# A change to a kernel

A Trainium2 kernel in Tile. Each change is traced through the code before it is run; then its result is given, and at the end why.

## The inputs

From the reference program:

~~~python
D_MODEL = 1024
BATCH = 1
SEQ = 256
DEPTH = 2
HEAD_DIM = 64
ATTN_SCALE = HEAD_DIM ** -0.5
SWA_HEADS = D_MODEL // 128
SWA_KV_HEADS = SWA_HEADS // 4
SWA_GROUP = SWA_HEADS // SWA_KV_HEADS
SWA_WINDOW = 128
SWA_BLOCK = 128
SC_WIDTH = D_MODEL // 2
SC_KSIZE = 3
MOBA_HEADS = D_MODEL // 128
MOBA_BLOCK = 256
MOBA_TOPK = 3
MOBA_QCHUNK = 32
N_ALIBI_HEADS = SWA_HEADS + MOBA_HEADS
FFN_HIDDEN = -(-8 * D_MODEL // (3 * 256)) * 256
ALPHA = (2 * DEPTH) ** 0.25
BETA = (8 * DEPTH) ** -0.25
LN_EPS = 1e-5
A_Q = SWA_HEADS * HEAD_DIM
A_KV = SWA_KV_HEADS * HEAD_DIM
C_QKV = MOBA_HEADS * HEAD_DIM
PROJ_SIZES = (A_Q, A_KV, A_KV,
              SC_WIDTH, SC_WIDTH, SC_WIDTH,
              C_QKV, C_QKV, C_QKV,
              D_MODEL, D_MODEL, D_MODEL)
PROJ_SPLITS = tuple(int(s) for s in np.cumsum(PROJ_SIZES)[:-1])
PROJ_WIDTH = int(sum(PROJ_SIZES))
CTX_LEN = 256
GRID_W = 64
EPS = 1e-6
HALF = 0.5
D_FF = 2816
N_ADA = 9
CONV_CH = 384
CONV_K = 31
N_HEADS = 8
def setup_inputs(seed=0):
    out = dict(first_inputs(seed))
    for name, value in second_inputs(seed + 1).items():
        if name != "x":
            out[name + "_2"] = value
    return out
def setup_inputs(seed=0):
    import zlib
    import numpy as np
    out = dict(_drawn_inputs(seed))
    spreads = {}
    factors = {'attn_sinks': 8.0,
     'ctx_2': 4.66,
     'g_ffn1_2': 8.0,
     'g_mix_2': 8.0,
     'b_dw_2': 32.433,
     'ln_g_conv_2': 46.503,
     'ln_b_conv_2': 51.507,
     'b_pw_conv_2': 32.049,
     'g_qnorm_2': 8.0,
     'w_uq_2': 2.749,
     'g_kvnorm_2': 8.0,
     'b_fourier_2': 31.445,
     'b_bgate_2': 24.105,
     'g_ffn2_2': 8.0,
     'g_final_2': 7.764}
    for name, (base, spread) in spreads.items():
        noise = np.random.default_rng([zlib.crc32(name.encode()), seed]).standard_normal(out[name].shape)
        drawn = base * np.exp(spread * noise) if base else spread * noise
        out[name] = jnp.asarray(drawn.astype(out[name].dtype))
    for name, factor in factors.items():
        out[name] = (out[name] * factor).astype(out[name].dtype)
    return out
~~~

## The kernel

This version passes the check below. Parts that the changes do not touch are left out, as marked.

~~~python
import numpy as np
import concourse.bass as bass
import concourse.tile as tile
from concourse import mybir
from concourse.masks import make_identity
F32 = mybir.dt.float32
F32R = mybir.dt.float32r
BF16 = mybir.dt.bfloat16
I32 = mybir.dt.int32
AF = mybir.ActivationFunctionType
ALU = mybir.AluOpType
AX = mybir.AxisListType
PSUM = bass.MemoryType.PSUM
P = 128
D = 1024
KD = D // P
T = 256
DEPTH = 2
# ... lines 19 to 26 stand in the diff
W1_G2 = [C_K, C_K + 1, C_Q + 2, C_K + 2, C_Q + 3, C_K + 3]
Z_A, Z_G, Z_CQ, Z_CKV, Z_KR, Z_F = 0, 3, 6, 9, 11, 12
W2_G1 = [Z_CKV, Z_CKV + 1, Z_KR, Z_CQ, Z_CQ + 1, Z_CQ + 2, Z_G, Z_A]
W2_G2 = [Z_G + 1, Z_A + 1, Z_G + 2, Z_A + 2, Z_F, Z_F + 1, Z_F + 2, Z_F + 3]
def _tiles(w):
    k, m = w.shape
    return w.reshape(k // P, P, m // P, P).transpose(0, 2, 1, 3)
# ... lines 34 to 37 left out
def _km(t, ms, ks=None):
    ks = range(t.shape[0]) if ks is None else ks
    return np.stack([t[k, m] for k in ks for m in ms])
# ... lines 41 to 63 stand in the diff
    return w.reshape(k, m // 64, 64)[:, perm].reshape(k, m)
def _rope_perm():
    return np.array([8, 9, 10, 11, 12, 13, 14, 15, 0, 1, 2, 3, 4, 5, 6, 7,
                     24, 25, 26, 27, 28, 29, 30, 31, 16, 17, 18, 19, 20, 21, 22, 23])
# ... lines 68 to 73 stand in the diff
        t = _tiles(w)
        b = [_km(t, W1_G1), _mk(t, W1_G2), _km(t, range(C_V, C_V + 4))]
        b.append(_mk(t, [m + j for j in range(4) for m in (B_H, B_C, B_B)]))
        b.append(_mk(t, [g + m for m in range(KD) for g in (G_A, G_B, G_C)]))
        wa = i["w_branch_a"][l].reshape(8, 64, D)[PERM_HEADS].reshape(512, D)
# ... lines 79 to 85 stand in the diff
        w = i["w_in_2"][l]
        kr = w[:, 1408:1440]
        zero = np.zeros((D, 64), w.dtype)
        t = _tiles(np.concatenate([w[:, :1408], zero, kr, kr[:, rp], w[:, 1440:]], axis=1))
        ukv = i["w_ukv_2"][l].reshape(256, 8, 128)
        tk = _tiles(ukv[:, :, :64].reshape(256, 512))
        tv = _tiles(ukv[:, :, 64:].reshape(256, 512))
        uq = i["w_uq_2"][l].reshape(384, 8, 96)
        tq = _tiles(np.concatenate([uq, uq[:, :, 64:][:, :, rp]], axis=2).reshape(384, 1024))
        tb = _tiles(i["w_bgate_2"][l])
        tp, to, tf = _tiles(i["w_pw_conv_2"][l]), _tiles(i["w_o_mla_2"][l]), _tiles(i["w_fourier_2"][l])
        mix = [_km(t, W2_G1), _mk(t, W2_G2), _km(tv, range(4))]
        for hp in range(4):
            mix += [_mk(tk, [hp]), _mk(tq, [2 * hp, 2 * hp + 1])]
# ... lines 100 to 109 stand in the diff
    return _chunks(out)
def _cols(v):
    return v.reshape(-1, P).T
_VECS1 = ["ln1_g", "ln1_b", "ln2_g", "ln2_b"]
_VECS2 = ["b_ada_2", "g_ffn1_2", "g_mix_2", "g_ffn2_2", "b_dw_2", "ln_g_conv_2", "ln_b_conv_2", "b_pw_conv_2",
# ... lines 115 to 117 left out
    def add(name, a):
        nonlocal n
        parts.append(a)
        at[name] = (n, a.shape[1])
        n += a.shape[1]
# ... lines 123 to 129 left out
    return np.ascontiguousarray(np.concatenate(parts, axis=1)), at
# ... lines 131 to 133 left out
    dist = []
# ... lines 135 to 139 left out
    dist = np.concatenate(dist, axis=1).astype(np.float32)
# ... lines 141 to 146 left out
    rope = np.zeros((P, T), np.float32)
# ... lines 148 to 157 left out
class Weights:
    def __init__(self, kb, dram, ahead_split, ahead_load):
        self.kb, self.dram, self.n = kb, dram, dram.shape[0]
        self.loaded = self.split = self.pos = 0
        self.raw, self.parts = {}, {}
        self.ahead_split, self.ahead_load = ahead_split, ahead_load
    def load(self, upto):
        kb = self.kb
        while self.loaded < min(upto, self.n):
            c = self.loaded
            m = 1 if c < 2 else min(kb.CPD, self.n - c)
            raw = kb.sb.tile([P, kb.CPD, 1024], F32, tag="raw", bufs=kb.NRAW, name=f"raw{c}")
            self.last_load = kb.nc.sync.dma_start(raw[:, :m, :], self.dram[c:c + m].rearrange("c p f -> p c f"))
            for j in range(m):
                self.raw[c + j] = raw[:, j, :]
            self.loaded += m
    def do_split(self, upto):
        kb = self.kb
        while self.split < min(upto, self.n):
            c = self.split
            self.load(c + 1)
            raw = self.raw.pop(c)
# ... lines 180 to 186 stand in the diff
            self.split += 1
    def get(self):
        c = self.pos
        self.pos += 1
        self.load(c + 1 + self.ahead_load)
# ... lines 192 to 205 stand in the diff
        if not (isinstance(bias, float) and bias == 0.0):
            kw["bias"] = bias
        if not (isinstance(scale, float) and scale == 1.0):
# ... lines 209 to 215 stand in the diff
        self.nc.vector.scalar_tensor_tensor(out, a, s, b, op0, op1)
    def ts(self, out, a, s1, s2, op0, op1=None):
        if op1 is None:
            self.nc.vector.tensor_scalar(out, a, s1, None, op0)
        else:
            self.nc.vector.tensor_scalar(out, a, s1, s2, op0, op1)
# ... lines 222 to 227 stand in the diff
    def bank(self, tag, name):
        self.n += 1
        return self.ps.tile([P, 2, T], F32, tag=tag, bufs={"mm": 4, "at": 2}.get(tag, 1), name=f"{name}_{self.n}")
    def vec(self, name, l=0):
        a, n = self.vec_at[(name, l)]
        return self.vecs[:, a:a + n]
# ... lines 234 to 241 stand in the diff
    def finish(self, side):
        if side in self.sides:
            self.sides.remove(side)
        for _ in side:
            pass
    def wtile(self):
        if self.cur_i == 8:
            if self.cur is not None:
                self.tick()
            self.cur, self.cur_i = self.w.get(), 0
        i = self.cur_i
        self.cur_i += 1
        return self.cur[0][:, i, :], self.cur[1][:, i, :]
# ... lines 255 to 261 left out
    def mm3(self, out, a, b, start, stop):
        self.mm(out, a[0], b[0], start, False)
        self.mm(out, a[0], b[1], False, False)
        self.mm(out, a[1], b[0], False, stop)
    def split_pair(self, name, src, scale=1.0):
        hi = self.slot(name + "h", True)
        lo = self.slot(name + "l", True)
        self.split_into(hi, lo, src, scale)
        return hi, lo
    def split_into(self, hi, lo, src, scale=1.0):
        self.act(hi, src, AF.Copy, scale=scale)
        if scale == 1.0:
            self.tt(lo, src, hi.bitcast(F32), ALU.subtract)
        else:
            self.stt(lo, src, scale, hi.bitcast(F32), ALU.mult, ALU.subtract)
    def split_affine(self, hi, lo, src, bias):
        self.act(hi, src, AF.Identity, bias=bias)
        self.stt(lo, src, bias, hi.bitcast(F32), ALU.add, ALU.subtract)
    def linear(self, nm, xs, ks, done, first_outer=0, name="mm"):
# ... lines 281 to 303 left out
        for _ in range(3):
# ... lines 305 to 310 left out
        bank = self.bank(tag, "cs")
# ... lines 312 to 320 left out
    def setup(self):
        nc, sb = self.nc, self.sb
        a = self.aps
        self.w = Weights(self, a["w"], self.NSPLIT - 2, 4)
# ... lines 325 to 347 stand in the diff
        self.cpad = [sb.tile([P, T + 2], F32, name=f"cpad{j}") for j in range(2)]
        for j in range(2):
# ... lines 350 to 363 stand in the diff
                with self.tc.issue_after(self.w.last_load.ins):
                    self.nc.sync.dma_start(raw, self.aps["w_ada"][l, c])
                for s in range(2):
                    if s == 1 and l == DEPTH - 1 and c >= 40:
                        continue
                    junk = self.sb.tile([P, 1024], BF16, tag="junk", bufs=1, name=f"junk{l}_{c}_{s}")
                    with self.tc.issue_after(self.w.last_split.ins):
                        self.nc.vector.scalar_tensor_tensor(
# ... lines 372 to 403 stand in the diff
                gt = hg
            self.hgt[(s, i)] = gt
    def layer_vectors(self, l):
        hb = self.sb.tile([P, 24], F32, tag="hbg", name=f"hbg{l}")
        self.ts(hb, self.vec("b_bgate_2", l), 0.5, None, ALU.mult)
        self.hbg = hb
        wd = self.sb.tile([P, 93], F32, tag="wdw", name=f"wdw{l}")
        self.ts(wd, self.vec("w_dw_2", l), 0.5, None, ALU.mult)
        self.wdw = wd
        lb = self.sb.tile([P, 3], F32, tag="hlb", name=f"hlb{l}")
# ... lines 414 to 422 stand in the diff
            state = {}
            def done(i, bank, n):
                if i % 2 == 0:
                    state["t"] = self.slot(name + "m")
                self.ffn_act(name, bank, state["t"], i % 2)
                if i % 2 == 1:
                    hi, lo = self.split_pair(name + "mid", state["t"])
                    for j in range(2):
                        mid[hs[i - 1 + j]] = (hi[:, j, :], lo[:, j, :])
            self.linear(2 * len(hs), xs, range(KD), done, first_outer, name)
        def down(hs, last):
            def done(i, bank, n):
                for j in range(n):
                    add(2 * i + j, bank[:, j, :], last)
            self.linear(KD, mid, hs, done, 0, name + "d")
        g = [list(range(a, b)) for a, b in GROUPS]
        if outer == 4:
            gu(g[0], 8)
        else:
            gu(g[0][:2], 4)
            gu(g[0][2:], 4)
        gu(g[1])
        down(g[0], False)
        gu(g[2])
        down(g[1], False)
        gu(g[3])
        before_last()
        down(g[2], False)
        down(g[3], True)
# ... lines 452 to 461 stand in the diff
            self.mm3(f, w, tuple(p.rearrange("p a b -> p (a b)") for p in x), start, stop)
        def gu_outer(hs):
            ws = []
            ts = [self.slot(name + "m") for _ in hs]
            for s in (1, 0):
                banks = [self.bank("mm", name) for _ in hs]
                n = 0
                for k in range(KD):
                    x = tuple(p[:, s, :] for p in us[k])
                    for m in range(2 * len(hs)):
                        if s == 1:
                            ws.append(self.wtile())
                        self.mm3(banks[m // 2][:, m % 2, :], ws[n], x,
# ... lines 475 to 483 stand in the diff
            banks = [self.bank("mm", name) for _ in range(2 * len(hs))]
            for k in range(KD):
                for m in range(2 * len(hs)):
                    prod(banks[m], self.wtile(), us[k], k == 0, k == KD - 1)
            for i in range(len(hs)):
                act(hs, i, banks[2 * i], banks[2 * i + 1])
        def gu(hs):
            for i in range(len(hs)):
                b = [self.bank("mm", name) for _ in range(2)]
                for m in range(2):
                    for k in range(KD):
                        prod(b[m], self.wtile(), us[k], k == 0, k == KD - 1)
                act(hs, i, *b)
        def down(hs, last):
            apart = 5 if last else KD
# ... lines 499 to 520 left out
        gu(g[1])
        down(g[0], False)
        gu(g[2])
        down(g[1], False)
# ... lines 525 to 530 stand in the diff
        ln = self.ln
        d = ln["r"][m // 2][:, m % 2, :]
        if m == 6:
            ln["r67"] = self.slot("r67")
            ln["q67"] = self.slot("q67")
# ... lines 536 to 543 left out
        if m == 5:
            sb = self.bank("at", "lns")
# ... lines 546 to 564 left out
    def layer_norm_end(self, gname, bname, l, xs, last):
        ln = self.ln
# ... lines 567 to 571 left out
        self.stt(v, sq, 1.0 / D, d2, ALU.mult, ALU.add)
        y = self.rsqrt(v)
        b = self.bank("at", "lnb")
        self.spread(b[:, 1, :], dl)
        self.spread(b[:, 0, :], y)
# ... lines 577 to 583 stand in the diff
            self.stt(d, d, g[:, k:k + 1], b[:, 0, :], ALU.mult, ALU.mult)
            if xs is not None:
# ... lines 586 to 595 stand in the diff
        d = self.dist[:, kind, :]
        n = 8 * kind + h
# ... lines 598 to 651 left out
    def mixer1(self, l, xs, xa):
# ... lines 653 to 668 left out
        vs = [v_a[:, 0, b * P:(b + 1) * P] for b in range(2)]
# ... lines 670 to 685 left out
        banks = [self.bank("mm", "cv") for _ in range(2)]
# ... lines 687 to 708 left out
        st = {}
# ... lines 710 to 725 left out
        got = []
# ... lines 727 to 738 left out
        self.linear(24, xs, range(KD), gg, 0, "g")
# ... lines 740 to 745 stand in the diff
                ops[4 * b + k] = (y[0][k // 2][:, k % 2, :], y[1][k // 2][:, k % 2, :])
        ms, parts = [], []
        cur = {}
        def br(i, bank):
# ... lines 750 to 752 left out
            while len(parts) >= 3:
# ... lines 754 to 761 left out
                if m % 2 == 1:
                    hi, lo = self.split_pair("mg", cur["t"], 0.5)
# ... lines 764 to 776 left out
        self.linear(KD, ms, range(KD), wo, 0, "wo")
# ... lines 778 to 784 stand in the diff
            t = self.slot("xa")
            self.nc.gpsimd.tensor_scalar(t, self.xs_raw[j], ALPHA, None, ALU.mult)
            xa.append(t)
        self.xs_raw = None
# ... lines 789 to 795 stand in the diff
                if last:
                    self.layer_norm_add(m, psum, x)
# ... lines 798 to 808 stand in the diff
    def rms_add(self, s, h, last=False):
        r = self.rms[s]
        q = self.slot("sq")
        self.act(q[:, 0, :], h, AF.Square)
        if last:
# ... lines 814 to 819 left out
    def rms_end(self, s, nfeat, eps=1e-6, tag="pv"):
        r = self.rms.pop(s)
        st = self.colsum([r[x] for x in ("q", "last") if x in r])
        v = self.small("v")
        self.ts(v, st, 1.0 / nfeat, eps, ALU.mult, ALU.add)
# ... lines 825 to 827 left out
        return b
# ... lines 829 to 837 stand in the diff
            self.rms_add(s, self.h[s][k // 2][:, k % 2, :], k == KD - 1)
    def pair_operands(self, name):
        hs = [self.slot(name + "h", True) for _ in range(4)]
        ls = [self.slot(name + "l", True) for _ in range(4)]
        return [t[:, j, :] for t in hs for j in range(2)], [t[:, j, :] for t in ls for j in range(2)]
    def both_operands(self, name):
        hs = [self.slot(name + "h", True) for _ in range(KD)]
        ls = [self.slot(name + "l", True) for _ in range(KD)]
        return hs, ls
    def ffn2_add(self, i, h, track):
        def add(s, m, psum, last):
            x = h[s][m // 2][:, m % 2, :]
            self.stt(x, psum, self.hgt[(s, i)][:, m:m + 1], x, ALU.mult, ALU.add)
            if last and s in track:
                self.rms_add(s, x, m == KD - 1)
        return add
    def low_norm(self, name, src, nk, g, nfeat, key):
        self.rms[key] = {"n": 0}
# ... lines 856 to 867 left out
        self.lows[key] = out
# ... lines 869 to 905 left out
    def key_nope(self, j, psum, kt):
        self.copy(j, kt[j][0:64, 0, :], psum[0:64, :])
        self.copy(j + 1, kt[j][0:64, 1, :], psum[64:128, :])
# ... lines 909 to 967 left out
        st = self.colsum([q[0][:, 0, :], a[2]])
# ... lines 969 to 979 left out
        st = self.colsum([q[0][:, 0, :], q[1][:, 0, :]])
# ... lines 981 to 998 left out
    def fourier_side(self, z, out):
# ... lines 1000 to 1004 left out
        for g in range(4):
# ... lines 1006 to 1014 left out
            for part in range(2):
                for tb in range(2):
                    x = tuple(t[:, tb, part * P:(part + 1) * P] for t in y)
                    self.mm3(fb[:, g % 2, :], x, c2(part, tb), n == 0, n == 3)
                    n += 1
            if g % 2 == 1:
                hi, lo = self.split_pair("ff", fb)
# ... lines 1022 to 1031 stand in the diff
            self.act(t[:, 0, :], tg, AF.Tanh, scale=0.5)
            self.stt(self.convpad[:, j, 16:16 + T], t[:, 0, :], 1.0, ta, ALU.add, ALU.mult)
        kt = [self.slot("kt") for _ in range(4)]
# ... lines 1035 to 1044 left out
        self.linear(8, us, range(KD), g1, 8, "z")
        self.key_rope(state["kr"][:, 0:1, :], kt, lat)
        self.sides.append(self.low_norm("ckv", [src[Z_CKV + k] for k in range(2)], 2,
# ... lines 1048 to 1053 stand in the diff
                conv_in(i + 1, bank[:, 0, :], bank[:, 1, :])
            else:
                zf.append(self.split_pair("zf", bank))
        self.linear(8, us, range(KD), g2, 0, "z2")
        src.clear()
# ... lines 1059 to 1063 left out
        vs = self.kv_values(self.lows["ckv"])
        q = []
        for hp in range(4):
            b = self.bank("mm", "kn")
            for k in range(2):
                self.mm3(b[:, 0, :], self.wtile(), self.lows["ckv"][k], k == 0, k == 1)
# ... lines 1070 to 1081 left out
        self.lows = {}
# ... lines 1083 to 1105 left out
        for i in range(12):
# ... lines 1107 to 1112 left out
            for j in range(2):
# ... lines 1114 to 1124 left out
                if b == 2 and m % 2 == 1:
                    hi, lo = self.split_pair("mg2", cur["t"], 0.5)
                    for jj in range(2):
                        ms.append((hi[:, jj, :], lo[:, jj, :]))
        gates.clear()
        def wo(i, bank, n):
            for j in range(n):
                m = 2 * i + j
# ... lines 1133 to 1145 stand in the diff
            src.append(t)
        self.linear(3, us, range(KD), done, 0, "zc")
# ... lines 1148 to 1175 stand in the diff
        hi, lo = self.pair_operands("w")
        self.ada_apply(s, i, self.h[s], self.rms_end(s, D), hi, lo)
        return list(zip(hi, lo))
    def block2(self, h_lat):
        self.h[0] = h_lat
# ... lines 1181 to 1216 stand in the diff
                def next_ctx():
                    self.ada_ready(1, 0)
                    self.u = self.both_operands("u")
                    self.norm_both(1, 0)
# ... lines 1221 to 1224 left out
            else:
                us = self.normed(0, 2)
# ... lines 1227 to 1231 left out
        for k in range(KD):
            if k % 2 == 0:
                t = self.slot("out")
            self.stt(t[:, k % 2, :], h[0][k // 2][:, k % 2, :], g[:, k:k + 1], b, ALU.mult, ALU.mult)
            self.nc.sync.dma_start(self.aps["out"][:, k, :], t[:, k % 2, :])
def build(tc, aps, vec_at):
# ... lines 1238 to 1244 stand in the diff
    return np.ascontiguousarray(a.T.reshape(KD, P, T).transpose(1, 0, 2))
def kernel(**inputs):
# ... lines 1247 to 1249 left out
    vecs, vec_at = _pack_vectors(i)
    dist, rope, dft = _tables()
# ... lines 1252 to 1266 left out
    aps = {}
# ... lines 1268 to 1275 left out
~~~

## The check

Each version is built for the chip and then run in the instruction-level simulator with its race detector on. The run must end, and the outputs must be finite and agree with the reference within bounds. A version can fail by a data race, a semaphore race, a deadlock, NaN or inf, wrong values, a read of memory that it has not written, or a refusal by the build. The simulator fills memory that was never written with NaN and refuses most reads of bytes that still belong to an earlier tile. Tile gives a tile its slot at its first write; tiles of one tag take their slots in the order in which the code first writes them, while other ready work may be reordered; a deadlock over slots is found when the kernel is built.

## Change 1, to the kernel above

~~~diff
--- before.py
+++ after.py
@@ -19,8 +19,12 @@
 NHID = 22
 ALPHA = (2 * DEPTH) ** 0.25
 NADA = 72
+ADA = [3.0, 9, 2.4, 1.25, 1.2, 15]
+CTX_AT = 0
 BIG = 1.0e30
 GROUPS = [(0, 4), (4, 10), (10, 16), (16, 22)]
+EARLY = [(0, 2), (2, 4), (4, 6), (6, 12)]
+GROUPS_E = [(0, 4), (4, 8), (8, 12), (12, 17), (17, 22)]
 PERM_HEADS = [0, 4, 1, 5, 2, 6, 3, 7]
 A_Q, A_K, A_V, B_H, B_B, B_C, C_Q, C_K, C_V, G_A, G_B, G_C = 0, 4, 5, 6, 10, 14, 18, 22, 26, 30, 38, 46
 W1_G1 = [A_K, A_V, A_Q, A_Q + 1, A_Q + 2, A_Q + 3, C_Q, C_Q + 1]
@@ -41,23 +45,20 @@
 def _mk(t, ms, ks=None):
     ks = range(t.shape[0]) if ks is None else ks
     return np.stack([t[k, m] for m in ms for k in ks])
-def _ffn_blocks(wg, wu, wd, outer):
+def _ffn_blocks(wg, wu, wd, outer, groups=GROUPS):
     tg, tu, td = _tiles(wg), _tiles(wu), _tiles(wd)
     out = []
     def gu(hs):
         return np.stack([t[k, h] for h in hs for t in (tg, tu) for k in range(KD)])
     def down(hs):
         return _mk(td, range(KD), hs)
-    g = [list(range(a, b)) for a, b in GROUPS]
+    g = [list(range(a, b)) for a, b in groups]
     for i in range(0, 4, outer):
         out.append(np.stack([t[k, h] for k in range(KD) for h in g[0][i:i + outer] for t in (tg, tu)]))
-    out.append(gu(g[1]))
-    out.append(down(g[0]))
-    out.append(gu(g[2]))
-    out.append(down(g[1]))
-    out.append(gu(g[3]))
-    out.append(down(g[2]))
-    out.append(down(g[3]))
+    for i in range(1, len(g)):
+        out.append(gu(g[i]))
+        out.append(down(g[i - 1]))
+    out.append(down(g[-1]))
     return out
 def _head_cols(w, perm):
     k, m = w.shape
@@ -68,6 +69,9 @@
 def _pack_weights(i):
     out = []
     ffn1 = [_ffn_blocks(i["w_ffn_gate"][l], i["w_ffn_up"][l], i["w_ffn_down"][l], 4) for l in range(DEPTH)]
+    tg, tu = _tiles(i["w1_ffn1_2"][0]), _tiles(i["w3_ffn1_2"][0])
+    early = [np.stack([t[k, h] for h in range(a, b) for t in (tg, tu) for k in range(KD)]) if b > a
+             else np.zeros((0, P, P), np.float32) for a, b in EARLY]
     for l in range(DEPTH):
         w = i["w_in"][l]
         w = np.concatenate([_head_cols(w[:, :512], PERM_HEADS), w[:, 512:]], axis=1)
@@ -79,7 +83,7 @@
         br = [_tiles(wa), _tiles(i["w_branch_b"][l]), _tiles(i["w_branch_c"][l])]
         b.append(np.stack([x[k, m] for m in range(KD) for x in br for k in range(4)]))
         b.append(_mk(_tiles(i["w_out"][l]), range(KD)))
-        out += b + ffn1[l]
+        out += b + [early[2 * l]] + ffn1[l] + [early[2 * l + 1]]
     rp = _rope_perm()
     for l in range(DEPTH):
         last = l == DEPTH - 1
@@ -100,10 +104,11 @@
         mix.append(_mk(tb, [g * KD + m for m in range(KD) for g in range(3)]))
         mix.append(np.stack([x[k, m] for m in range(KD) for x in (tp, to, tf) for k in range(x.shape[0])]))
         mix.append(_mk(_tiles(i["w_out_2"][l]), range(KD)))
-        out += _ffn_blocks(i["w1_ffn1_2"][l], i["w3_ffn1_2"][l], i["w2_ffn1_2"][l], 2)
+        f = i["w1_ffn1_2"][l], i["w3_ffn1_2"][l], i["w2_ffn1_2"][l]
+        out += _ffn_blocks(*f, 2) if l else _ffn_blocks(*f, 4, GROUPS_E)
         if last:
-            out += [_mk(t, [Z_CKV, Z_CKV + 1, Z_KR]), _km(tv, range(4)), _mk(tk, range(4))]
-            out += mix
+            out += [_mk(t, [Z_CKV, Z_CKV + 1, Z_KR]), mix[0], _km(tv, range(4)), _mk(tk, range(4))]
+            out += mix[1:]
         else:
             out += mix + mix
         out += _ffn_blocks(i["w1_ffn2_2"][l], i["w3_ffn2_2"][l], i["w2_ffn2_2"][l], 2)
@@ -180,7 +185,11 @@
             hi = kb.sb.tile([P, 8, P], F32R, tag="wh", bufs=kb.NSPLIT, name=f"wh{c}")
             lo = kb.sb.tile([P, 8, P], F32R, tag="wl", bufs=kb.NSPLIT, name=f"wl{c}")
             f = hi.rearrange("p a b -> p (a b)")
-            kb.act(f, raw, AF.Copy)
+            if c == 0:
+                with kb.tc.issue_after(kb.first.ins):
+                    kb.act(f, raw, AF.Copy)
+            else:
+                kb.act(f, raw, AF.Copy)
             self.last_split = kb.nc.vector.tensor_tensor(
                 lo.rearrange("p a b -> p (a b)"), raw, f.bitcast(F32), ALU.subtract)
             self.parts[c] = (hi, lo)
@@ -192,14 +201,14 @@
         self.do_split(c + 1 + self.ahead_split)
         return self.parts.pop(c)
 class Kernel:
-    NRAW, NSPLIT, NS, NADA, CPD = 6, 6, 46, 2, 1
+    NRAW, NSPLIT, NS, NADA, CPD = 6, 5, 45, 2, 1
     def __init__(self, tc, sb, ps, aps, vec_at):
         self.tc, self.nc, self.sb, self.ps = tc, tc.nc, sb, ps
         self.aps, self.vec_at = aps, vec_at
         self.n = 0
         self.sides = []
         self.ticks = 0
-        self.ada_jobs, self.ada_every, self.ada_next = [], 1.0, 0.0
+        self.ada_jobs, self.ada_next = [], 0.0
         self.cur, self.cur_i = None, 8
     def act(self, out, in_, func, bias=0.0, scale=1.0, accum_out=None):
         kw = {}
@@ -209,7 +218,7 @@
             kw["scale"] = scale
         if accum_out is not None:
             kw["accum_out"] = accum_out
-        self.nc.scalar.activation(out, in_, func, **kw)
+        return self.nc.scalar.activation(out, in_, func, **kw)
     def tt(self, out, a, b, op):
         self.nc.vector.tensor_tensor(out, a, b, op)
     def stt(self, out, a, s, b, op0, op1):
@@ -222,6 +231,9 @@
     def slot(self, name, r=False, shape=(P, 2, T)):
         self.n += 1
         return self.sb.tile(list(shape), F32R if r else F32, tag="s", bufs=self.NS, name=f"{name}_{self.n}")
+    def nn(self):
+        self.n += 1
+        return self.n
     def small(self, name, n=2):
         self.n += 1
         return self.sb.tile([P, n], F32, tag="small", bufs=24, name=f"{name}_{self.n}")
@@ -234,8 +246,8 @@
     def tick(self):
         self.ticks += 1
         if self.ada_jobs and self.ticks >= self.ada_next:
-            self.ada_jobs.pop(0)()
-            self.ada_next += self.ada_every
+            self.ada_next += self.ada_jobs[0][1]
+            self.ada_jobs.pop(0)[2]()
         for s in list(self.sides):
             if next(s, "end") == "end":
                 self.sides.remove(s)
@@ -325,23 +337,22 @@
         self.xs_raw = [self.slot("x") for _ in range(4)]
         for j in range(4):
             nc.sync.dma_start(self.xs_raw[j], a["x"][:, 2 * j:2 * j + 2, :])
-        self.w.load(4)
+            self.w.load(j + 1)
         nv = a["vecs"].shape[1]
         self.vecs = sb.tile([P, nv], F32, name="vecs")
         self.ident = sb.tile([P, P], F32, name="ident")
         self.ones768 = sb.tile([P, P], F32, name="ones768")
         nc.gpsimd.memset(self.ones768, 1.0 / 768)
         make_identity(nc, self.ident)
-        nc.scalar.dma_start(self.vecs, a["vecs"])
+        nc.sync.dma_start(self.vecs, a["vecs"])
         self.dist = sb.tile([P, 2, 384], F32, name="dist")
-        nc.scalar.dma_start(self.dist, a["dist"].rearrange("p (a b) -> p a b", a=2))
+        nc.sync.dma_start(self.dist, a["dist"].rearrange("p (a b) -> p a b", a=2))
         self.rope = sb.tile([P, T], F32, name="rope")
-        nc.scalar.dma_start(self.rope, a["rope"])
         self.dft_h = sb.tile([P, 1280], F32R, name="dft_h")
         self.dft_l = sb.tile([P, 1280], F32R, name="dft_l")
         self.cb = sb.tile([P, 2, D], F32, name="cb")
-        nc.scalar.dma_start(self.cb[:, 0, :], a["c"].partition_broadcast(P))
-        nc.scalar.dma_start(self.cb[:, 1, :], a["c_ctx"].partition_broadcast(P))
+        nc.sync.dma_start(self.cb[:, 0, :], a["c"].partition_broadcast(P))
+        nc.sync.dma_start(self.cb[:, 1, :], a["c_ctx"].partition_broadcast(P))
         self.mods = sb.tile([P, DEPTH, 2, NADA], F32, name="mods")
         self.convpad = sb.tile([P, 3, T + 32], F32, name="convpad")
         nc.gpsimd.memset(self.convpad, 0.0)
@@ -350,14 +361,14 @@
             nc.gpsimd.memset(self.cpad[j], 0.0)
     def setup_late(self):
         nc = self.nc
+        nc.scalar.dma_start(self.rope, self.aps["rope"])
         d = [self.slot("dft") for _ in range(3)]
         for j in range(3):
             n = min(512, 1280 - 512 * j)
             f = d[j].rearrange("p a b -> p (a b)")[:, :n]
             nc.scalar.dma_start(f, self.aps["dft"][:, 512 * j:512 * j + n])
             self.split_into(self.dft_h[:, 512 * j:512 * j + n], self.dft_l[:, 512 * j:512 * j + n], f)
-    def ada_plan(self, l, lo, hi, every):
-        self.ada_flush()
+    def ada_plan(self, l, lo, hi, every, wait=None):
         def job(c):
             def run():
                 raw = self.sb.tile([P, 1024], F32, tag="ada", bufs=self.NADA, name=f"ada{l}_{c}")
@@ -372,32 +383,37 @@
                             junk, raw, 1.0, self.cb[:, s, :], ALU.mult, ALU.mult,
                             accum_out=self.mods[:, l, s, c:c + 1])
             return run
-        self.ada_jobs = [job(c) for c in range(lo, hi)]
+        if not self.ada_jobs:
+            self.ada_next = self.ticks + (every if wait is None else wait)
         if l == 0 and lo == 0:
-            self.ada_jobs.insert(0, lambda: self.act(self.cb, self.cb, AF.Silu))
-        self.ada_every = every
-        self.ada_next = self.ticks + every
-    def ada_flush(self):
-        while self.ada_jobs:
-            self.ada_jobs.pop(0)()
+            self.ada_jobs.append(((0, 0), every, lambda: self.act(self.cb, self.cb, AF.Silu)))
+        self.ada_jobs += [((l, c), every, job(c)) for c in range(lo, hi)]
+    def ada_flush(self, key):
+        while self.ada_jobs and self.ada_jobs[0][0] < key:
+            self.ada_jobs.pop(0)[2]()
+    def ada_add(self, l, s, n0, n1):
+        m = self.mods[:, l, s, n0:n1]
+        self.tt(m, m, self.vec("b_ada_2", l)[:, n0:n1], ALU.add)
+        return m
     def ada_ready(self, l, i):
-        self.ada_flush()
+        n0, n1 = 3 * i * KD, (3 * i + 2) * KD
+        self.ada_flush((l, n1))
         for s in range(2):
-            n0, n1 = 3 * i * KD, 3 * (i + 1) * KD
-            if l == DEPTH - 1 and s == 1:
-                n1 = min(n1, 40)
-            if n1 <= n0:
+            if l == DEPTH - 1 and s == 1 and n1 > 40:
                 continue
-            m = self.mods[:, l, s, :]
-            self.tt(m[:, n0:n1], m[:, n0:n1], self.vec("b_ada_2", l)[:, n0:n1], ALU.add)
-            self.mod[(s, "sh", i)] = m[:, n0:n0 + KD]
+            m = self.ada_add(l, s, n0, n1)
+            self.mod[(s, "sh", i)] = m[:, :KD]
             am = self.sb.tile([P, KD], F32, tag=f"am{s}{i}", name=f"am{l}_{s}{i}")
             g = self.vec(("g_ffn1_2", "g_mix_2", "g_ffn2_2")[i], l)
-            self.stt(am, m[:, n0 + KD:n0 + 2 * KD], 1.0, g, ALU.add, ALU.mult)
+            self.stt(am, m[:, KD:], 1.0, g, ALU.add, ALU.mult)
             self.amul[(s, i)] = am
-            if n1 < n0 + 3 * KD:
+    def ada_gate(self, l, i):
+        n0, n1 = (3 * i + 2) * KD, (3 * i + 3) * KD
+        self.ada_flush((l, n1))
+        for s in range(2):
+            if l == DEPTH - 1 and s == 1 and n1 > 40:
                 continue
-            gt = m[:, n0 + 2 * KD:n1]
+            gt = self.ada_add(l, s, n0, n1)
             if i != 1:
                 hg = self.sb.tile([P, KD], F32, tag=f"hg{s}{i}", name=f"hg{l}_{s}{i}")
                 self.ts(hg, gt, 0.5, None, ALU.mult)
@@ -414,9 +430,9 @@
         self.ts(lb, self.vec("ln_b_conv_2", l), 0.5, None, ALU.mult)
         self.hlb = lb
     def ffn_act(self, name, bank, tmp, j):
-        s = self.slot(name + "s")
-        self.act(s[:, 0, :], bank[:, 0, :], AF.Silu)
-        self.tt(tmp[:, j, :], s[:, 0, :], bank[:, 1, :], ALU.mult)
+        t = tmp[:, j, :]
+        self.act(t, bank[:, 0, :], AF.Silu)
+        self.tt(t, t, bank[:, 1, :], ALU.mult)
     def ffn_single(self, name, xs, outer, add, before_last=lambda: None):
         mid = {}
         def gu(hs, first_outer=0):
@@ -452,10 +468,9 @@
     def ffn_both(self, name, us, add, ctx_done=lambda: None):
         mid = {}
         def act(hs, i, bg, bu):
-            s = self.slot(name + "s")
             t = self.slot(name + "m")
-            self.act(s, bg, AF.Silu)
-            self.tt(t, s, bu, ALU.mult)
+            self.act(t, bg, AF.Silu)
+            self.tt(t, t, bu, ALU.mult)
             mid[hs[i]] = self.split_pair(name + "mid", t)
         def prod(out, w, x, start, stop):
             f = out.rearrange("p a b -> p (a b)")
@@ -475,9 +490,7 @@
                                  k == 0 and m % 2 == 0, k == KD - 1 and m % 2 == 1)
                         n += 1
                 for i in range(len(hs)):
-                    t = self.slot(name + "s")
-                    self.act(t[:, s, :], banks[i][:, 0, :], AF.Silu)
-                    self.tt(ts[i][:, s, :], t[:, s, :], banks[i][:, 1, :], ALU.mult)
+                    self.ffn_act(name, banks[i], ts[i], s)
             for i in range(len(hs)):
                 mid[hs[i]] = self.split_pair(name + "mid", ts[i])
         def gu_outer_shared(hs):
@@ -525,6 +538,78 @@
         gu(g[3])
         down(g[2], False)
         down(g[3], True)
+    def early_tiles(self, n):
+        a, b = EARLY[n]
+        return [(self.sb.tile([P,2,T],F32,tag="em",bufs=3,name=f"em_{self.nn()}"), self.slot("emh", True), self.slot("eml", True)) for _ in range(a, b, 2)]
+    def ffn_early(self, n, tiles):
+        hs = list(range(*EARLY[n]))
+        if not hs:
+            return
+        def done(i, bank, _):
+            t, hi, lo = tiles[i // 2]
+            self.ffn_act("e", bank, t, i % 2)
+            if i % 2 == 1:
+                self.split_into(hi, lo, t)
+                for j in range(2):
+                    self.early[hs[i - 1 + j]] = (hi[:, j, :], lo[:, j, :])
+        self.linear(2 * len(hs), self.uc, range(KD), done, 0, "e")
+    def ffn_rest(self, name, us, uc, add, ctx_done):
+        mid = {}, self.early
+        xs = us, uc
+        state = [{}, {}]
+        def act(s, h, bank):
+            st = state[s]
+            if h % 2 == 0:
+                st["t"] = self.slot(name + "m")
+            self.ffn_act(name, bank, st["t"], h % 2)
+            if h % 2 == 1:
+                hi, lo = self.split_pair(name + "mid", st["t"])
+                for j in range(2):
+                    mid[s][h - 1 + j] = (hi[:, j, :], lo[:, j, :])
+        def gu(hs):
+            for h in hs:
+                ss = (0,) if h < EARLY[-1][1] else (0, 1)
+                banks = [self.bank("mm", name) for _ in ss]
+                for m in range(2):
+                    for k in range(KD):
+                        w = self.wtile()
+                        for s in ss:
+                            self.mm3(banks[s][:, m, :], w, xs[s][k], k == 0, k == KD - 1)
+                for s in ss:
+                    act(s, h, banks[s])
+        def down(hs, last):
+            apart = 5 if last else KD
+            for m in range(apart):
+                b = self.bank("mm", name + "d")
+                for j, k in enumerate(hs):
+                    w = self.wtile()
+                    for s in (1, 0):
+                        self.mm3(b[:, s, :], w, mid[s][k], j == 0 and s == 1, j == len(hs) - 1 and s == 0)
+                for s in (1, 0):
+                    add(s, m, b[:, s, :], last)
+            ws = []
+            for s in (1, 0):
+                n = 0
+                for m in range(apart, KD):
+                    b = self.bank("mm", name + "d")
+                    for j, k in enumerate(hs):
+                        if s == 1:
+                            ws.append(self.wtile())
+                        self.mm3(b[:, s, :], ws[n], mid[s][k], j == 0, j == len(hs) - 1)
+                        n += 1
+                    add(s, m, b[:, s, :], last)
+                if s == 1 and last:
+                    ctx_done()
+        g = [list(range(a, b)) for a, b in GROUPS_E]
+        self.linear(8, us, range(KD), lambda i, bank, _: act(0, i, bank), 8, name)
+        for i in range(1, len(g)):
+            gu(g[i])
+            down(g[i - 1], False)
+            for h in g[i - 1]:
+                del mid[0][h], mid[1][h]
+        us.clear()
+        uc.clear()
+        down(g[-1], True)
     def layer_norm_begin(self):
         self.ln = {"r": [self.slot("r") for _ in range(4)]}
     def layer_norm_add(self, m, psum, scale_x):
@@ -577,7 +662,6 @@
         g, bb = self.vec(gname, l), self.vec(bname, l)
         his = [self.slot("xh", True) for _ in range(4)] if xs is not None else None
         los = [self.slot("xl", True) for _ in range(4)] if xs is not None else None
-        res = []
         for k in range(KD):
             d = ln["r"][k // 2][:, k % 2, :]
             self.tt(d, d, b[:, 1, :], ALU.subtract)
@@ -586,10 +670,8 @@
                 hi, lo = his[k // 2][:, k % 2, :], los[k // 2][:, k % 2, :]
                 self.split_affine(hi, lo, d, bb[:, k:k + 1])
                 xs.append((hi, lo))
-            if k % 2 == 0:
-                res.append(self.slot("res"))
-            f = 1.0 if last else ALPHA
-            self.nc.gpsimd.tensor_scalar(res[k // 2][:, k % 2, :], d, bb[:, k:k + 1], f, ALU.add, ALU.mult)
+            self.nc.gpsimd.tensor_scalar(d, d, bb[:, k:k + 1], 1.0 if last else ALPHA, ALU.add, ALU.mult)
+        res = ln["r"]
         self.ln = None
         return res
     def softmax_step(self, kind, h, logits, cols, l):
@@ -740,6 +822,8 @@
         self.finish(side_a)
         self.finish(side_c)
         xs.clear()
+        if l == 0 and CTX_AT == 0:
+            self.ctx_first()
         ops = {}
         for b, y in enumerate((ya, yb, yc)):
             for k in range(4):
@@ -778,7 +862,11 @@
     def block1(self):
         xs, xa = [], []
         for j in range(4):
-            hi, lo = self.split_pair("x", self.xs_raw[j])
+            hi, lo = self.slot("xh", True), self.slot("xl", True)
+            a = self.act(hi, self.xs_raw[j], AF.Copy)
+            self.tt(lo, self.xs_raw[j], hi.bitcast(F32), ALU.subtract)
+            if j == 0:
+                self.first = a
             for i in range(2):
                 xs.append((hi[:, i, :], lo[:, i, :]))
         for j in range(4):
@@ -789,7 +877,9 @@
         for l in range(DEPTH):
             self.mixer1(l, xs, xa)
             xs = []
+            et = self.early_tiles(2 * l)
             xa = self.layer_norm_end("ln1_g", "ln1_b", l, xs, False)
+            self.ffn_early(2 * l, et)
             self.layer_norm_begin()
             def add(m, psum, last, xa=xa):
                 x = xa[m // 2][:, m % 2, :]
@@ -798,11 +888,18 @@
                 else:
                     self.tt(x, x, psum, ALU.add)
             last = l == DEPTH - 1
-            self.ffn_single("f", xs, 4, add, self.ctx_first if last else lambda: None)
+            def before_last():
+                if l == 0 and CTX_AT == 1:
+                    self.ctx_first()
+                if last:
+                    self.ada_gate(0, 0)
+            self.ffn_single("f", xs, 4, add, before_last)
             xs = None if last else []
+            self.et = self.early_tiles(2 * l + 1)
             xa = self.layer_norm_end("ln2_g", "ln2_b", l, xs, last)
             if l == 0:
                 self.setup_late()
+                self.ffn_early(1, self.et)
         return xa
     def rms_begin(self, s):
         self.rms[s] = {"n": 0}
@@ -829,9 +926,9 @@
     def ada_apply(self, s, i, h, b, hi, lo):
         am, sh = self.amul[(s, i)], self.mod[(s, "sh", i)]
         for k in range(KD):
-            t = self.slot("an")
-            self.stt(t[:, 0, :], h[k // 2][:, k % 2, :], am[:, k:k + 1], b, ALU.mult, ALU.mult)
-            self.split_affine(hi[k], lo[k], t[:, 0, :], sh[:, k:k + 1])
+            t = self.sb.tile([P, T], F32, tag="an", bufs=3, name=f"an_{self.nn()}")
+            self.stt(t, h[k // 2][:, k % 2, :], am[:, k:k + 1], b, ALU.mult, ALU.mult)
+            self.split_affine(hi[k], lo[k], t, sh[:, k:k + 1])
     def rms_all(self, s):
         self.rms_begin(s)
         for k in range(KD):
@@ -1022,10 +1119,9 @@
                 for j in range(2):
                     out.append((hi[:, j, :], lo[:, j, :]))
             yield
-    def mixer2(self, l, s, us, h, kctx, vctx, before_out):
+    def mixer2(self, l, s, us, h, kctx, vctx, before_out, after_first=lambda: None):
         lat = s == 0
         src = {}
-        self.lows = {}
         state = {}
         def conv_in(j, tg, ta):
             t = self.slot("tg")
@@ -1048,6 +1144,7 @@
                                         self.vec("g_kvnorm_2", l), 256, "ckv"))
         self.sides.append(self.low_norm("cq", [src[Z_CQ + k] for k in range(3)], 3,
                                         self.vec("g_qnorm_2", l), 384, "cq"))
+        after_first()
         zf = []
         def g2(i, bank, n):
             if i < 2:
@@ -1133,13 +1230,18 @@
                 x = h[m // 2][:, m % 2, :]
                 self.stt(x, bank[:, j, :], self.hgt[(s, 1)][:, m:m + 1], x, ALU.mult, ALU.add)
                 self.rms_add(s, x, m == KD - 1)
+        if self.hgt.get("layer") != l:
+            self.hgt["layer"] = l
+            self.ada_gate(l, 1)
+            self.ada_ready(l, 2)
+            self.ada_gate(l, 2)
         before_out()
         self.rms_begin(s)
         self.linear(KD, ms, range(KD), wo, 0, "wo2")
         return kt, vs
     def ctx_keys(self, l, us):
         kt = [self.slot("ktc") for _ in range(4)]
-        src = []
+        src, vs = [], []
         def done(i, bank, n):
             t = self.slot("lowc")
             self.copy(i, t[:, :n, :], bank[:, :n, :])
@@ -1148,28 +1250,32 @@
         us.clear()
         self.key_rope(src[1][:, 0:1, :], kt, False)
         self.lows = {}
-        for _ in self.low_norm("ckvc", [src[0][:, k, :] for k in range(2)], 2, self.vec("g_kvnorm_2", l), 256, "ckv"):
-            pass
-        xs = self.lows["ckv"]
-        vs = self.kv_values(xs)
-        for hp in range(4):
-            b = self.bank("mm", "knc")
-            for k in range(2):
-                self.mm3(b[:, 0, :], self.wtile(), xs[k], k == 0, k == 1)
-            self.key_nope(hp, b[:, 0, :], kt)
-        self.lows = {}
-        return kt, vs
-    def ctx_first(self):
-        self.rms, self.lows = {}, {}
+        side = self.low_norm("ckvc", [src[0][:, k, :] for k in range(2)], 2, self.vec("g_kvnorm_2", l), 256, "ckvc")
+        self.sides.append(side)
+        def rest():
+            self.finish(side)
+            xs = self.lows.pop("ckvc")
+            vs.extend(self.kv_values(xs))
+            for hp in range(4):
+                b = self.bank("mm", "knc")
+                for k in range(2):
+                    self.mm3(b[:, 0, :], self.wtile(), xs[k], k == 0, k == 1)
+                self.key_nope(hp, b[:, 0, :], kt)
+        return kt, vs, rest
+    def load_ctx(self):
         h = [self.slot("hc") for _ in range(4)]
         for j in range(4):
             self.nc.sync.dma_start(h[j], self.aps["ctx"][:, 2 * j:2 * j + 2, :])
+        return h
+    def ctx_first(self):
+        self.rms, self.lows, self.early = {}, {}, {}
         self.mod, self.amul, self.hgt = {}, {}, {}
         self.ada_ready(0, 0)
-        self.h = [None, h]
-        self.u = self.both_operands("u")
+        self.h = [None, self.load_ctx()]
         self.rms_all(1)
-        self.norm_both(1, 0)
+        self.uc = self.normed(1, 0)
+        self.h[1] = None
+        self.ada_plan(0, 16, 24, ADA[1])
     def norm_both(self, s, i):
         self.ada_apply(s, i, self.h[s], self.rms_end(s, D), *([t[:, s, :] for t in x] for x in self.u))
     def normed(self, s, i):
@@ -1181,36 +1287,47 @@
         h = self.h
         for l in range(DEPTH):
             last = l == DEPTH - 1
+            got = {}
             if l == 0:
                 self.rms_all(0)
-            self.norm_both(0, 0)
-            us = list(zip(*self.u))
-            self.u = None
+                us = self.normed(0, 0)
+                self.ffn_early(3, self.et)
+                h[1] = self.load_ctx()
+            else:
+                self.norm_both(0, 0)
+                us = list(zip(*self.u))
+                self.u = None
             for s in range(2):
                 self.rms_begin(s)
-            got = {}
-            self.ada_plan(l, 24, 72, 1.25)
+            self.ada_plan(l, 24, 72, ADA[3]) if l else self.ada_plan(l, 24, 72, ADA[4], ADA[5])
+            if l:
+                self.ada_gate(l, 0)
             def ctx_done():
                 self.ada_ready(l, 1)
-                self.ada_ready(l, 2)
                 got["c"] = self.normed(1, 1)
-            self.ffn_both(f"a{l}", us, self.ffn2_add(0, h, (0, 1)), ctx_done)
+            if l == 0:
+                uc, self.uc = self.uc, None
+                self.ffn_rest(f"a{l}", us, uc, self.ffn2_add(0, h, (0, 1)), ctx_done)
+                self.early = None
+            else:
+                self.ffn_both(f"a{l}", us, self.ffn2_add(0, h, (0, 1)), ctx_done)
             del us
             self.layer_vectors(l)
             def lat_norm():
                 got["x"] = self.normed(0, 1)
             if not last:
                 kctx, vctx = self.mixer2(l, 1, got.pop("c"), h[1], None, None, lat_norm)
+                rest = lambda: None
             else:
                 lat_norm()
-                kctx, vctx = self.ctx_keys(l, got.pop("c"))
+                kctx, vctx, rest = self.ctx_keys(l, got.pop("c"))
             def ctx_norm():
                 self.u = self.both_operands("u")
                 self.norm_both(1, 2)
-            self.mixer2(l, 0, got.pop("x"), h[0], kctx, vctx, (lambda: None) if last else ctx_norm)
-            del kctx, vctx
+            self.mixer2(l, 0, got.pop("x"), h[0], kctx, vctx, (lambda: None) if last else ctx_norm, rest)
+            del kctx, vctx, rest
             if not last:
-                self.ada_plan(1, 0, 24, 2.4)
+                self.ada_plan(1, 0, 24, ADA[2])
                 self.norm_both(0, 2)
                 us = list(zip(*self.u))
                 self.u = None
@@ -1238,7 +1355,7 @@
     with tc.tile_pool(name="sb", bufs=1) as sb, tc.tile_pool(name="ps", bufs=1, space=PSUM) as ps:
         kb = Kernel(tc, sb, ps, aps, vec_at)
         kb.setup()
-        kb.ada_plan(0, 0, 24, 9.0)
+        kb.ada_plan(0, 0, 16, ADA[0])
         h = kb.block1()
         kb.block2(h)
 def _feature_major(a):
~~~

### Trace

1. The hunks, in the diff's order.
 - Constants `ADA`, `CTX_AT = 0`, `EARLY`, `GROUPS_E`.
 - `_ffn_blocks` loops over a group list. `_pack_weights` places `early[2l]` before `ffn1[l]` and `early[2l+1]` after it, and last-layer ctx tiles move behind `mix[0]`.
 - `do_split` orders the chunk-0 split behind `kb.first`. NSPLIT goes 6→5, NS 46→45. `act` returns its instruction.
 - `tick` and the `ada_*` functions use keyed jobs. `ada_ready` loses the gate to `ada_gate`.
 - `setup` moves loads to sync; `rope` moves to `setup_late`.
 - `ffn_act` and `act` drop the `s` tile. New: `early_tiles`, `ffn_early`, `ffn_rest`, tags `em` (3) and `an` (3).
 - `layer_norm_end` writes its result into `ln["r"]`.
 - `ctx_first` moves into `mixer1`. `ctx_keys` returns `rest`, run by `after_first`. `block2` is rewired.

2. SBUF space. Each `wh`/`wl` tile is 8·128·4 = 4096 B, so one fewer of each frees 8192; one `s` slot frees 2048. `em` adds 3·2048 = 6144 and `an` adds 3·1024 = 3072. The net is −1024 B per partition, so space closes.

3. Is the weight order still the consumption order? `ffn_early(0)` calls `linear(4, ..., 0)`, needing 4·8 = 32 tiles; `early` packs h, then gate/up, then k, for two h: 32. Early 3 has six h: 96. In `ffn_rest`, `linear(8, us, ..., 8)` is k-outer over eight m, matching the first block `for k ... for h in g[0] for t`, since `outer=4` covers 0..3. `gu` takes h, m, k. `down` takes m, k, the last three m of the last group included. Groups of 5 give 80 and 40 tiles, both multiples of 8. The order agrees.

4. Ctx tiles in layer 1: `ctx_keys` takes 24, `g1` takes 64 (`mix[0]`), then `rest` takes `kv_values` (8) and `tk` (4·2 = 8). The packing is `[...24], mix[0], tv, tk, mix[1:]`. `after_first()` stands directly after the two `sides.append` calls and before `g2`. Equal.

5. Are the mids complete? Ctx h 0..11 come from `self.early`: (0,2), (2,4), (4,6), (6,12). `gu` computes only s=0 for `h < 12` and both from 12. Group (12,17) ends on even h=16: `st["t"]` is made there and split at h=17, the first trip of the next `gu`. `down(g[3])` runs after that `gu`, so `mid[s][16]` exists. The last pair is 20, 21. `del mid[0][h], mid[1][h]` finds every key.

6. PSUM. In `gu`, m=0 completes its k loop before m=1 starts with `k == 0`; that start clears has_written bits, not data, as the Trainium skill's PSUM page states. `down` interleaves both halves of one bank, and only `j == 0 and s == 1` starts, so s=0 finds clear bits and overwrites. `banks` holds at most two of four `mm` tiles per h.

7. Slots in `ffn_rest`, 45 available. Held: `us` 8, `uc` 8, early 12, `h[0]` 4, `h[1]` 4, which is 36. After g0: 40. In g1, the first pair gives 42, the second `m` tile 43, its hi and lo 45. That fits exactly. `down(g[0])` frees four latent and four early slots, and its adds take none (`last` is False). g2 peaks at 32+4+4+1 = 41. In g3, 28 + g2's 4 + 8 for h 12..15 + two half tiles is 42. Layer 1's `ffn_both`: 16+8+8+12+1 = 45. No cycle here.

8. Slots in `block1`. `ffn_single` at l=1 holds 8+4+12+1, plus `uc` 8 and early 6: 39. `mixer1` at l=1 now carries `uc` 8 and early 4. Its known content is xs 8, xa 4, the three y's 12, plus gates and attention temporaries whose storage lies in left-out lines. That total cannot be formed, so a slot cycle remains possible but is not shown.

9. Split slots: does NSPLIT 5 strand `gu_outer`? It keeps 8·4 = 32 weight tiles, four chunks, for its second pass. Five slots hold them; later splits wait for the s=0 reads, which depend on none of those splits. `ffn_rest.down` keeps 15 tiles from 25 to 39, chunks 3 and 4. Both fit.

10. Modulation jobs. Keys pop in order: (0,0) Silu, (0,0..15), then 16..23 after `ctx_first`. `ada_ready(0,0)` flushes keys below (0,16). `ada_gate(0,0)` at layer 1's `before_last` flushes below 24, before `hgt[(s,0)]` is read in `ffn2_add`. `ada_ready(0,1)` flushes below 40 in `ctx_done`. The gate 1, ready 2, gate 2 triple runs once per layer through `hgt["layer"]`, before `wo`. Layer 1 gets `ada_gate(1,0)` before `ffn_both`. Each range gets its bias once. For l=1, s=1, columns from 40 are unwritten; `n1 > 40` skips ready 2 and gates 1 and 2. Every read column is written.

11. In-place writes. In `layer_norm_end`, `split_affine` reads `d` before the GpSimd `tensor_scalar(d, d, ...)`, and Tile orders that write after those reads. All operands are SBUF. In `ffn_act`, `tt(t, t, bank...)` has one PSUM input, within VectorE's limit.

12. Names and moved reads. `self.first` is set in `block1` before the first `get`, and both instructions are ACT. `self.uc` and `self.early` are made in layer 0's `mixer1`, before `ffn_early(0)`. `rope` loads in `setup_late`, before any `key_rope`. `h[1]` is reloaded before `ffn_rest` updates it; the earlier copy fed only the norm. `em` needs at most three live tiles. `self.lows` is `{}` before the first `mixer2` and again in `ctx_keys`; "ckvc" is apart from "ckv", so the concurrent norms do not collide. Their PSUM tags in `colsum` are partly unseen.

13. Weighing: order, bias ranges, bits and counted slots all close. The riskiest new pressure is the 45-slot peak in `ffn_rest`, which fits exactly. The residual risk is a slot deadlock in layer 1's `mixer1`. The forecast is a pass.

Verdict before the run: it passes the check (chance of passing: 73 in 100).

### Result

The version passed the check.

## Why change 1 passed

A near version was refused by the build:

~~~text
ValueError: Not enough space for pool "sb" with 235.46875 kb per partition, max_allocated=0 in MemoryType.SB. There was 207.8740234375 kb per partition left
  Pool allocated at kernel.py:1343
  line 1377, in kernel: build(tc, aps, vec_at)
  line 1343, in build: with tc.tile_pool(name="sb", bufs=1) as sb, tc.tile_pool(name="ps", bufs=1, space=PSUM) as ps:
~~~

From that version to this one (the hunks that bear on the fault; 15 others are left out):

~~~diff
--- before.py
+++ after.py
@@ -198,5 +202,5 @@
         return self.parts.pop(c)
 class Kernel:
-    NRAW, NSPLIT, NS, NADA, CPD = 6, 6, 46, 2, 1
+    NRAW, NSPLIT, NS, NADA, CPD = 6, 5, 45, 2, 1
     def __init__(self, tc, sb, ps, aps, vec_at):
         self.tc, self.nc, self.sb, self.ps = tc, tc.nc, sb, ps
@@ -537,5 +541,5 @@
     def early_tiles(self, n):
         a, b = EARLY[n]
-        return [(self.sb.tile([P,2,T],F32,tag="em",bufs=2,name=f"em_{self.nn()}"), self.sb.tile([P,2,T],F32R,tag="emid",bufs=12,name=f"emh_{self.nn()}"), self.sb.tile([P,2,T],F32R,tag="emid",bufs=12,name=f"eml_{self.nn()}")) for _ in range(a, b, 2)]
+        return [(self.sb.tile([P,2,T],F32,tag="em",bufs=3,name=f"em_{self.nn()}"), self.slot("emh", True), self.slot("eml", True)) for _ in range(a, b, 2)]
     def ffn_early(self, n, tiles):
         hs = list(range(*EARLY[n]))
@@ -919,5 +927,5 @@
         am, sh = self.amul[(s, i)], self.mod[(s, "sh", i)]
         for k in range(KD):
-            t = lo[k].bitcast(F32)
+            t = self.sb.tile([P, T], F32, tag="an", bufs=3, name=f"an_{self.nn()}")
             self.stt(t, h[k // 2][:, k % 2, :], am[:, k:k + 1], b, ALU.mult, ALU.mult)
             self.split_affine(hi[k], lo[k], t, sh[:, k:k + 1])
~~~

The easiest place to break was SBUF space, because the change adds the early ctx tiles. `NRAW, NSPLIT, NS, NADA, CPD = 6, 5, 45, 2, 1`, together with `self.slot("emh", True)`, keeps it right. The early operands take slots of tag "s" instead of a tag of their own.

The rule comes from the message: a pool must fit in what is left per partition, here 207.8740234375 kb. The near version asked for 235.46875.

The differing lines give that gap. Its "emid" tag held 12·2048 = 24576 B, its "em" 2·2048 = 4096 B, with 46 "s" slots and 6 split pairs. This version drops "emid" (−24576), one "s" slot (−2048) and one `wh`/`wl` pair (−8192). It adds one "em" (+2048) and three "an" tiles (+3072). The net is −29696 B, or 29 KiB, so the pool is 206.46875 KiB and 1439 B remain. By this sum one more 2048 B slot would be refused (not run).

Tag "s" must then carry the early operands in 45 slots. `self.tt(t, t, bu, ALU.mult)` and `ffn_act`'s `self.tt(t, t, bank[:, 1, :], ALU.mult)` free the old `name + "s"` tile, and "an" takes the norm temporary out of the tag. The counted peak in `ffn_rest` is 45, exactly full. In `ffn_both` the code order asks for more: at the end of `gu(g[2])`, before `down(g[1])`, it is 16 for `us`, 8 for `h`, 12 and 12 for the two groups' operands and 1 for the product, or 49.

On a chip. No chip run of this version is shown, and a pass in the simulator leaves that open.

The trace in hindsight. Step 2 decided it: −8192 −2048 +6144 +3072 = −1024 B against the passing kernel. The message agrees with the sum: the near version adds 28 KiB to that kernel (24576 + 4096 B), and 235.46875 − 28 = 207.46875 KiB is under the limit, as a kernel that was built must be. Step 7 is false in one place: its 45 for `ffn_both` is the count of `gu(g[1])` only, and `gu(g[2])` asks for 49. The conclusion that there is no cycle still stands, as the build shows. A likely reason is that `down` of the group before takes no "s" slot and can run while the last splits wait. Step 7 also leaves out group (17, 22): 24 held, 8 for h 12 to 15, 4 for h 16 and 17, 4 for h 18 and 19, then 2 half tiles. That is 42 in all, and `us` has had its last read before the 4 operand slots at h=21 are first written, so 45 suffice. Step 13's "counted slots all close" therefore holds for `ffn_rest`, but not as a plain count for `ffn_both`. Step 8 on layer 1's `mixer1` and step 12 on `colsum` tags rest on left-out lines; the build settles the slot doubt, and the run the values.

To carry over. When a change adds a pool tag with its own buffers, sum bytes times bufs for every tag that moves. When it shares an existing tag instead, recount that tag's live tiles group by group, the last group included.
